# A change to a kernel

A Trainium2 kernel in raw Bass. Each change is traced through the code before it is run; then its result is given, and at the end why.

## The inputs

From the reference program:

~~~python
D_MODEL = 1024
BATCH = 1
SEQ = 512
DEPTH = 1
GDN_HEADS = 4
GDN_HEAD_DIM = 128
GDN_WIDTH = GDN_HEADS * GDN_HEAD_DIM
CONV_WIDTH = 4
CHUNK = 64
SWA_HEADS = 8
SWA_HEAD_DIM = 64
SWA_WIDTH = SWA_HEADS * SWA_HEAD_DIM
DILATED_CONFIGS = ((128, 1), (512, 4), (2048, 16))
BAND_BLOCK = 128
MIX_WIDTH = GDN_WIDTH + SWA_WIDTH
IN_SIZES = (3 * GDN_WIDTH, GDN_WIDTH, GDN_HEADS, GDN_HEADS, SWA_WIDTH, SWA_WIDTH, SWA_WIDTH)
IN_COLS = sum(IN_SIZES)
IN_SPLITS = tuple(int(c) for c in np.cumsum(IN_SIZES)[:-1])
D_FF = 2816
FFN_CONV_WIDTH = 3
RMS_EPS = 1e-6
L2_EPS = 1e-6
SSM_GROUP = 16
SSM_STATE = 64
SSM_WIDTH = D_MODEL // 2
SSM_GROUPS = SSM_WIDTH // SSM_GROUP
HEAD_DIM = 64
N_HEADS = D_MODEL // HEAD_DIM
N_KV = N_HEADS // 4
HPG = N_HEADS // N_KV
ATTN_WIDTH = N_HEADS * HEAD_DIM
KV_WIDTH = N_KV * HEAD_DIM
CMP_BLOCK = 32
CMP_STRIDE = 16
CMP_HIDDEN = 4 * HEAD_DIM
SLC_BLOCK = 64
SLC_TOPK = 16
WINDOW = 512
Q_CHUNK = 64
FORCED_SCORE = 1e4
N_GROUPS = 4
EPS = 1e-6
def setup_inputs(seed=0):
    out = dict(first_inputs(seed))
    for name, value in second_inputs(seed + 1).items():
        if name != "x":
            out[name + "_2"] = value
    return out
def setup_inputs(seed=0):
    import zlib
    import numpy as np
    out = dict(_drawn_inputs(seed))
    spreads = {}
    factors = {'ln1': 2.932,
     'gdn_norm': 5.278,
     'ln2': 3.687,
     'ada_b_2': 3.891,
     'norm1_g_2': 8.0,
     'ssm_lam_re_2': 8.0,
     'ssm_lam_im_2': 5.3,
     'ssm_log_dt_2': 5.835,
     'ssm_b_re_2': 7.019,
     'ssm_b_im_2': 7.405,
     'ssm_c_re_2': 8.0,
     'ssm_c_im_2': 7.351,
     'nsa_cmp_pos_2': 8.0,
     'norm2_g_2': 3.656,
     'moe_b_group_2': 8.0,
     'moe_b_expert_2': 8.0,
     'final_g_2': 2.786}
    for name, (base, spread) in spreads.items():
        noise = np.random.default_rng([zlib.crc32(name.encode()), seed]).standard_normal(out[name].shape)
        drawn = base * np.exp(spread * noise) if base else spread * noise
        out[name] = __import__('jax').numpy.asarray(drawn.astype(out[name].dtype))
    for name, factor in factors.items():
        out[name] = (out[name] * factor).astype(out[name].dtype)
    return out
~~~

## The kernel

This version passes the check below. Parts that the changes do not touch are left out, as marked.

~~~python
import itertools
import math
from contextlib import ExitStack
from dataclasses import dataclass
import numpy as np
import concourse.bass as bass
from concourse import mybir
F32 = mybir.dt.float32
ALU = mybir.AluOpType
ACT = mybir.ActivationFunctionType
AX = mybir.AxisListType.X
NEG = -1e30
# ... lines 13 to 17 left out
NPAIR = NEXP // 2
# ... lines 19 to 22 left out
BASE = 40856
HX_END = BASE + 8192
def layout(items):
    at, n = {}, 0
    for name, *shape in items:
        w = int(np.prod(shape))
        at[name] = (n, shape)
# ... lines 30 to 73 left out
class Signals:
    def __init__(self, nc, ctx, counted, ps):
        self.nc, self.ctx, self.counted, self.ps = nc, ctx, counted, ps
        self.sems, self.n, self.value, self.place = {}, {}, {}, {}
# ... lines 78 to 85 left out
    def at(self, name, *key):
        return self.sem(name), 1 if self.counted is None else self.counted[0][(name, *key)]
# ... lines 88 to 104 left out
    def take(self, key, *until, hold=False, among=tuple(range(8))):
        turn = self.next.get(among, 0)
        while among[turn] in self.held:
            turn = (turn + 1) % len(among)
        b = among[turn]
        self.next[among] = (turn + 1) % len(among)
        for sig in self.out[b]:
            self.pe.wait_ge(*self.s.at(*sig))
        self.out[b] = until
        self.s.place[key] = b
        if hold:
            self.held.add(b)
        return self.ps[:, b, :]
    def drop(self, key):
        self.held.discard(self.s.place[key])
class Memory:
    def __init__(self, nc, ctx):
        self.nc, self.ctx, self.n = nc, ctx, 0
        self.A = ctx.enter_context(nc.sbuf_tensor("arena", [128, BASE], F32))
# ... lines 124 to 131 left out
        hx, units = self.upper(upper, "hx", [128, 2, 8, 512], F32R), self.upper(upper, "units", [128, 4, 2, 512], F32R)
        self.hx = {"in": hx}
# ... lines 134 to 175 left out
    def at(self, o, *shape):
        n = math.prod(shape)
        if o < BASE:
            assert o + n <= BASE, (o, n)
            ap = self.A[:, o:o + n]
        else:
            ap = self.plain[:, o - self.plain_at:o - self.plain_at + n]
        if len(shape) == 2:
            ap = ap.rearrange("p (a b) -> p a b", a=shape[0])
        elif len(shape) == 3:
            ap = ap.rearrange("p (a b c) -> p a b c", a=shape[0], b=shape[1])
        return ap
    def new(self, *shape):
        n = math.prod(shape)
        if self.top < BASE < self.top + n:
            self.top = self.plain_at
        o = self.top
        self.top += n
        assert self.top <= ARENA, self.top
        return self.at(o, *shape)
# ... lines 196 to 215 left out
    def project_views(self):
        p = self.pbase
        self.yT = self.new(8, 512)
# ... lines 219 to 244 left out
    def gdn_views(self):
        o_c = self.pbase + 4096
        self.X_all = self.at(o_c + 4096, 4, 512)
# ... lines 248 to 260 stand in the diff
        assert self.at(self.top, 128).offset == self.bb.offset
        self.Ke, self.O = self.at(BASE, 4, 512), self.at(BASE + 2048, 4, 512)
        self.mt, self.Kd = self.O[:, :, 0:256], self.yT[:, 0:4, :]
        self.PT, self.WT = self.BT[:, :, 0:256], self.QT
        self.S, self.vn, self.Sd = [self.X_all[:, i, :] for i in range(2)], self.X_all[:, 2, :], self.X_all[:, 3, :]
# ... lines 266 to 277 left out
    def mix_views(self):
# ... lines 279 to 300 left out
        assert self.ng_tmp.offset == self.hid[0].offset
        self.gv = self.gates.rearrange("p t (b h) -> p t b h", b=3)
    def nsa_views(self):
# ... lines 304 to 307 left out
        self.nsa_P = [self.at(HX_END + 512 * i, 512) for i in range(4)] + self.nsa_more[0:2] + [self.at(7232, 512), self.fin1]
        self.nsa_T = [self.at(HX_END + 2048 + 512 * i, 512) for i in range(3)] + self.nsa_more[2:]
        self.nsa_st = self.at(HX_END + 3584, 3, 128)
# ... lines 311 to 351 left out
        p, o, new = self.pbase, self.o_att, self.new
# ... lines 353 to 397 left out
def w8(r, n=512):
    return r[:, 0:8 * n].rearrange("p (k n) -> p k n", k=8)
# ... lines 400 to 415 left out
class Piece:
# ... lines 417 to 420 left out
    @property
# ... lines 422 to 450 left out
class Chunk:
    name: str
    load: str
    w: object
    kn: int
    part: str
    tokens: bool
    act: object = None
    ready: tuple = ()
    first: bool = True
# ... lines 461 to 466 stand in the diff
        self.turn = 0
        for c in range(3):
# ... lines 469 to 471 left out
        for n in range(2):
            self.load(f"w_out{n}", I["w_out"][n], 1 + n)
# ... lines 474 to 478 left out
        for n in range(2):
            for i, kn in enumerate((8, 8, 6)):
                self.load(f"down{n}{i}", I["w_down"][3 * n + i][:, 0:kn * 512])
# ... lines 482 to 499 left out
        r = lambda name: m.ring[self.ring[name][0]]
        for c in range(7):
# ... lines 502 to 508 stand in the diff
            for i, kn in enumerate((8, 8, 6)):
                w = r(f"down{n}{i}")[:, 0:kn * 512].rearrange("p (k n) -> p k n", k=kn)
                self.add(Chunk(f"down{n}{i}", f"down{n}{i}", w, kn, "mid", True, m.act[:, 8 * i:8 * i + kn, :],
                               (("gemm_dve", "act", 8 * i + kn - 1),), i == 0, i == 2, f"down{n}"))
        for c in range(6):
            self.add(Chunk(f"w2_{c}", f"w2_{c}", w8(r(f"w2_{c}")), 8, "mid", c == 4))
        self.narrow("wng", "mid")
        w = r("glu")[:, 0:2048].rearrange("p (k n) -> p k n", k=4)
        self.add(Chunk("glu", "glu", w, 4, "late", False, m.uT, (("merge_act", "gelu"),)))
        for c in range(2):
            self.add(Chunk(f"w2_{6 + c}", f"w2_{6 + c}", w8(r(f"w2_{6 + c}")), 8, "late", False))
            self.add(Chunk(f"w2_{8 + c}", f"w2_{8 + c}", w8(r(f"w2_{8 + c}")), 8, "late", False))
            self.add(Chunk(f"nsa_wo{c}", f"nsa_wo{c}", w8(r(f"nsa_wo{c}")), 8, "late", False, m.attT,
                           (("nsa_act", "T", 7),)))
            w = r("ssm_wo").rearrange("p (k n) -> p k n", k=4)[:, :, 512 * c:512 * c + 512]
            self.add(Chunk(f"ssm_wo{c}", "ssm_wo", w, 4, "late", False, m.ssT, (("gemm_dve", "glu", 3),)))
        for n in range(2):
            self.add(Chunk(f"w_out2{n}", f"w_out2{n}", w8(r(f"w_out2{n}")), 8, "late", True, m.mT))
# ... lines 527 to 530 left out
        self.ring[name] = (slot, src)
    def units_of(self, part):
        return sum(p == part for p, _ in self.step_of)
# ... lines 534 to 540 stand in the diff
                    continue
                u = self.units_of(c.part)
                self.unit[c.name, k, kind] = u
                self.step_of[c.part, u] = ("step", c.name, k)
    def halves(self, m, part, u):
        if isinstance(u, tuple):
            return m.hx["mid"][:, 0, u[2], :], m.hx["mid"][:, 1, u[2], :]
# ... lines 548 to 552 left out
    def eviction(self, c, i):
        n = c.name
        if n in ("w_in0", "w_in1", "w_in2"):
            return (("gemm_act", "pad", 4 * int(n[-1]) + i),)
        if n == "w_in3":
            return (("gemm_act", "z", i),)
        if n == "w_in4":
            return (("gemm_act", "qb", i),)
        if n == "w_in5":
            return (("gemm_dve", "kb", i),)
        if n == "w_in6":
            return (("gemm_act", "vb", i),)
        if n.startswith("gu"):
            f = 2 * int(n[2:]) + i % 2
            return (("gemm_act", "fpad", f),) if i < 2 else (("gemm_dve", "act", f),)
        if n.startswith("w_out") or n.startswith("down"):
            return (("gemm_dve", "add", c.acc, i),)
        if n in ("w2_0", "w2_1"):
            return ((("gemm_act", "gemm_dve")[i % 2], "q2", 4 * int(n[-1]) + i),)
        if n == "w2_2":
            return (("gemm_dve", "kvc", i),)
        if n == "w2_3":
            return (("gemm_dve", "kt2", i),)
        if n == "w2_4":
            return (("gemm_act", "vsw", i),)
        if n == "w2_5":
            return ((("gemm_act", "gemm_dve")[i % 2], "u2", i),)
        if n == "glu":
            return (("gemm_act", "glu", i),)
        if n in ("w2_6", "w2_7", "w2_8", "w2_9"):
            return (("gemm_act", "sg", n, i),)
        if n.startswith("nsa_wo"):
            return (("gemm_dve", "ma", int(n[-1]), i),)
        return (("gemm_dve", "ms", int(n[-1]), i),)
def act_program(nc, m, s, p, I):
    a, at, up = nc.scalar, s.at, s.up
# ... lines 589 to 591 left out
        return func(dst, src, ACT.Copy, scale=scale)
    def fence(i):
        a.drain().then_inc(*up("fence_act", i))
        a.wait_ge(*at("fence_pe", i))
        a.wait_ge(*at("fence_dve", i))
        a.wait_ge(*at("fence_pool", i))
# ... lines 598 to 600 left out
    def hi_of(c, k, kind, src):
        u = p.unit[c.name, k, kind]
        if not isinstance(u, tuple) and u >= 4:
            a.wait_ge(*at("gemm_pe", *p.step_of[c.part, u - 4]))
# ... lines 605 to 618 left out
    def units(name, *ks):
        c = p.chunks[name]
        for k in ks:
            hi_of(c, k, "w", c.w[:, k, :])
    def first_gemm(name, n, dst, x, r, hx_hi, ahead=3):
        if ahead:
            units(name, ahead - 1)
# ... lines 626 to 628 left out
        for f in range(8):
            hx_hi(f)
            if f == 0 and not ahead:
# ... lines 632 to 641 stand in the diff
            if name.startswith("w_out2"):
                a.wait_ge(*at("gemm_pool", "mT", k // 4, k % 4))
            if c.act is not None:
                hi_of(c, k, "a", c.act[:, k, :])
            for i in ITEMS[6 if name == "down00" else c.kn].get(k, ()):
                if before:
                    item(before, i)
            if between:
                between(k)
    def narrow(name, n, w, part):
        u = p.unit[name]
        if u >= 4:
            a.wait_ge(*at("gemm_pe", *p.step_of[part, u - 4]))
        copy(m.units[part][:, u % 4, 0, 0:8 * n], w.rearrange("p k n -> p (k n)")).then_inc(*up("gemm_act", "nhi", name))
    def item(name, i):
        c = p.chunks[name]
        b = s.bank(c.acc, i)
# ... lines 659 to 665 stand in the diff
            else:
                a.wait_ge(*at("gemm_dve", "fconv", f, 2))
                func(m.facc[f % 2], m.facc[f % 2], ACT.Silu).then_inc(*up("gemm_act", "fsilu", f))
# ... lines 669 to 675 stand in the diff
                a.wait_ge(*at("gemm_dve", "conv", f - 2, 3))
            copy(m.cpad[f % 2][:, 3:515], b).then_inc(*up("gemm_act", "pad", f))
# ... lines 678 to 804 left out
    def hx_hi(f):
        a.wait_ge(*at("norm_pe", "xt", "ln1", f))
        copy(m.hx["in"][:, 0, f, :], s.bank("hx", "ln1", f), C["ln1"][:, f:f + 1]).then_inc(*up("norm_act", "hi", "ln1", f))
# ... lines 808 to 810 left out
    for c, name in enumerate(WIN):
        if c:
            gemm(name, WIN[c - 1])
# ... lines 814 to 817 left out
    fence(0)
    g = m.g
    G3 = lambda i: g[:, i, :].rearrange("p (t h) -> p t h", t=4)
    def gdn_front():
        ch = Chain(a, s, "gdn_act")
        lb = m.lgt.rearrange("p (t c) -> p t c", t=4)
        a.wait_ge(*at("gdn_dve", "absx"))
        func(G3(0), lb[:, :, 0:4], ACT.Exp, scale=-1.0).then_inc(*up("gdn_act", "expb"))
        ch(func(G3(11), G3(11), ACT.Exp, scale=-1.0))
        func(m.al, C["alog"], ACT.Exp).then_inc(*up("gdn_act", "alog"))
        func(G3(11), G3(11), ACT.Ln, bias=1.0).then_inc(*up("gdn_act", "softplus"))
        for i in range(43):
            yield
            if i == 6:
                a.wait_ge(*at("gdn_dve", "gdiff"))
                func(m.dl.rearrange("p a h -> p (a h)"), s.bank("gdn", "g")[:, 32:64],
                     ACT.Exp).then_inc(*up("gdn_act", "dl"))
                func(g[:, 5, :], g[:, 5, :], ACT.Exp).then_inc(*up("gdn_act", "egl"))
                func(g[:, 3, :], g[:, 2, :], ACT.Exp).then_inc(*up("gdn_act", "eg"))
            t, n = GDN_TURN.get(i - 1, (0, 0))
            if n == 2:
                a.wait_ge(*at("gdn_pe", "qkv", t, 2))
                a.wait_ge(*at("gdn_dve", "beta"))
                for h in range(4):
                    copy(m.Vb[:, t, H4[h]], s.bank("gdn", "qkv", t, 2)[:, H4[h]],
                         g[:, 0, 4 * t + h:4 * t + h + 1]).then_inc(*up("gdn_act", "qkv", t, 2))
            if i == 41:
                root("gqk", m.g[:, 6:8, :].rearrange("p a b -> p (a b)"), m.rs_tmp[:, 0:32])
    run(attention("swa", SWA, m.swa_P, m.swa_T, m.swa_st, m.yT[:, 4:8, :]), (gdn_front(), FRONT_PACE))
    fence(1)
    for t in range(4):
        for n, dst in enumerate((m.KT, m.BT, m.QT, m.DT)):
            a.wait_ge(*at("gdn_pe", "op", t, n))
            copy(dst[:, t, :], s.bank("gdn", "op", t, n)).then_inc(*up("gdn_act", "op", t, n))
    def first_X(t):
        a.wait_ge(*at("gdn_pe", "X", t))
        copy(m.X[:, t, :], s.bank("gdn", "X", t)[:, 0:256]).then_inc(*up("gdn_act", "X", t))
    for t in range(4):
        pv = s.bank("gdn", "decay", t)
        a.wait_ge(*at("gdn_pe", "decay", t))
        for h in range(4):
            ins = func(m.X[:, t, Q4[h]], pv[:, Q4[h]], ACT.Exp, bias=g[:, 12, 4 * t + h:4 * t + h + 1])
            ins.then_inc(*up("gdn_act", "E", t))
# ... lines 861 to 863 left out
    for lv in range(5):
        for t in range(4):
            a.wait_ge(*at("gdn_pe", "Y", lv, t))
# ... lines 867 to 872 stand in the diff
    func(m.rs_tmp[:, 63:64], ones1, ACT.Sqrt)
    for c in range(8):
        t, rows, other = c // 2, H64[c % 2], H64[1 - c % 2]
        if 0 < c < 7:
            for h, q in enumerate(H4):
                a.wait_ge(*at("gdn_dve", "S", c, h // 2))
                copy(m.Sd[:, q], m.S[c % 2][:, q], m.dl[:, c, h:h + 1]).then_inc(*up("gdn_act", "Sd", c, h // 2))
# ... lines 880 to 882 left out
        copy(m.O[rows, t, :], s.bank("gdn", "o", c)[other, :]).then_inc(*up("gdn_act", "O", c))
        if c % 2:
            a.wait_ge(*at("gdn_act", "O", c))
            for h in range(4):
                func(m.osq[:, t, H4[h]], m.O[:, t, H4[h]], ACT.Square,
                     accum_out=g[:, 1, 4 * t + h:4 * t + h + 1]).then_inc(*up("gdn_act", "osq", t, h))
    root("goB", g[:, 1, 12:16], m.rs_tmp[:, 0:4])
# ... lines 890 to 902 stand in the diff
            square("ln2", 0, 0, k - 3, m.x)
    gemm("w_out1", "w_out0", between)
    begin("gu0")
    units("gu0", 0, 1)
    for t in range(4):
        a.wait_ge(*at("gemm_dve", "add", "w_out1", t))
        square("ln2", 0, 1, t, m.x)
    root("ln2", m.r4, m.rs_tmp[:, 0:4])
    def hx_hi(f):
        a.wait_ge(*at("norm_pe", "xt", "ln2", f))
        copy(m.hx["mid"][:, 0, f, :], s.bank("hx", "ln2", f), C["ln2"][:, f:f + 1]).then_inc(*up("norm_act", "hi", "ln2", f))
# ... lines 914 to 916 left out
    for c, name in enumerate(GU):
        if c:
            gemm(name, GU[c - 1])
    for c, name in enumerate(DOWN):
        def between(k):
            if c == 4:
                t, j = divmod(k, 2)
                a.wait_ge(*(at("norm_dve", "xl", 0, t) if j else at("gemm_dve", "add", "down0", t)))
                square("n1", j, 0, t, m.xl if j else m.x)
        gemm(name, None if c else "gu10", between)
# ... lines 927 to 932 left out
    for t in range(4):
        if t < 3:
            a.wait_ge(*at("gemm_dve", "add", "down1", t))
# ... lines 936 to 939 left out
    def hx_hi(f):
        a.wait_ge(*at("norm_dve", "copied", "n1", f))
        copy(m.hx["mid"][:, 0, f, :], m.hx_tmp1[f % 4]).then_inc(*up("norm_act", "hi", "n1", f))
    first_gemm("w2_0", "n1", m.x, m.xl, m.r8, hx_hi)
    for c, name in enumerate(W2):
        def between(k):
# ... lines 946 to 951 left out
        if c:
            gemm(name, W2[c - 1], between)
# ... lines 954 to 959 left out
    a.wait_ge(*at("gemm_dve", "lo", "mid", p.unit["w2_4", 7, "w"]))
# ... lines 961 to 963 left out
    def cmp_gates():
        a.wait_ge(*at("gemm_pe", "rows", "wng"))
# ... lines 966 to 997 left out
    for c, name in enumerate(MERGE):
        def between(k):
# ... lines 1000 to 1002 left out
    def between(k):
# ... lines 1004 to 1008 left out
    def between(k):
        if 3 <= k < 7:
            a.wait_ge(*at("gemm_dve", "add", "w_out20", k - 3))
# ... lines 1012 to 1016 left out
    for t in range(4):
        a.wait_ge(*at("gemm_dve", "add", "w_out21", t))
# ... lines 1019 to 1088 left out
def dve_program(nc, m, s, p):
    v, at, up = nc.vector, s.at, s.up
    K, C, ident, ones = m.K, m.C, m.ident, m.ones
    tt, ts, stt = v.tensor_tensor, v.tensor_scalar, v.scalar_tensor_tensor
    SUB, ADD, MUL = ALU.subtract, ALU.add, ALU.mult
    RND, INV2PI = 12582912.0, 0.15915494309189535
    def fence(i):
        v.drain().then_inc(*up("fence_dve", i))
        v.wait_ge(*at("fence_pe", i))
        v.wait_ge(*at("fence_act", i))
        v.wait_ge(*at("fence_pool", i))
# ... lines 1100 to 1112 left out
    def first_lo(name, n, part, scale, ahead):
        H = m.hx[part]
        for f in range(8):
            v.wait_ge(*at("norm_act", "hi", n, f))
            stt(H[:, 1, f, :], s.bank("hx", n, f), scale[:, f:f + 1], H[:, 0, f, :].bitcast(F32), MUL,
                SUB).then_inc(*up("norm_dve", "lo", n, f))
            units(name, f + ahead)
# ... lines 1120 to 1123 left out
    def units(name, *ks):
        c = p.chunks[name]
        for k in ks:
            if k < 8 and c.lo[k % 2] == "V":
                lo_of(c, k, "w", c.w[:, k, :])
    def lo_of(c, k, kind, src):
        u = p.unit[c.name, k, kind]
# ... lines 1131 to 1139 stand in the diff
                lo_of(c, k, "a", c.act[:, k, :])
            for i in ITEMS[6 if name == "down00" else c.kn].get(k, ()):
                if before:
                    item(before, i)
            if between:
                between(k)
# ... lines 1146 to 1151 left out
    def narrow_out(name, n, tmp):
        v.wait_ge(*at("gemm_pe", "narrow", name))
        v.tensor_copy(tmp[0:n, :], s.bank("narrow", name)[0:n, :]).then_inc(*up("gemm_dve", "narrow", name))
# ... lines 1155 to 1161 stand in the diff
            if i < 2:
                v.wait_ge(*at("gemm_act", "fpad", f))
                for j in range(3):
                    wj = C["fconv"][:, j, f:f + 1]
                    if j == 0:
                        ins = ts(acc, pad[:, 0:512], wj, None, MUL)
                    else:
                        v.wait_ge(*at("gemm_dve", "fconv", f, j - 1))
                        ins = stt(acc, pad[:, j:j + 512], wj, acc, MUL, ADD)
                    ins.then_inc(*up("gemm_dve", "fconv", f, j))
            else:
                v.wait_ge(*at("gemm_act", "fsilu", f))
                tt(m.act[:, f, :], acc, b, MUL).then_inc(*up("gemm_dve", "act", f))
        elif name in ("w_in0", "w_in1", "w_in2"):
            f = 4 * int(name[-1]) + i
            acc, pad = m.cacc[f % 2], m.cpad[f % 2]
# ... lines 1178 to 1180 left out
            for j in range(4):
                wj = C["cqkv"][:, j, f:f + 1]
                if j == 0:
                    ins = ts(acc, pad[:, 0:512], wj, None, MUL)
                else:
                    v.wait_ge(*at("gemm_dve", "conv", f, j - 1))
                    ins = stt(acc, pad[:, j:j + 512], wj, acc, MUL, ADD)
                ins.then_inc(*up("gemm_dve", "conv", f, j))
        elif name in ("w_in5", "w2_3"):
            dst, key = (m.kbT, "kb") if name == "w_in5" else (m.kTs, "kt2")
            v.wait_ge(*at(*done))
            v.tensor_copy(dst[:, i, :], b).then_inc(*up("gemm_dve", key, i))
        elif name.startswith(("w_out", "down")):
            n = int(c.acc[-1])
            x = m.x4 if name.startswith("w_out2") else m.x
            dst = x[:, i, n * 512:(n + 1) * 512]
            v.wait_ge(*at(*done))
            if name == "w_out20":
                tt(b, b, m.grow[:, n * 512:(n + 1) * 512], MUL).then_inc(*up("gemm_dve", "scaled", c.acc, i))
                v.wait_ge(*at("gemm_dve", "scaled", c.acc, i))
            tt(dst, dst, b, ADD).then_inc(*up("gemm_dve", "add", c.acc, i))
        elif name in ("w2_0", "w2_1"):
            if i % 2:
                f = 4 * int(name[-1]) + i
                v.wait_ge(*at(*done))
# ... lines 1206 to 1212 left out
        elif name == "w2_5":
            if i % 2:
                v.wait_ge(*at(*done))
# ... lines 1216 to 1219 left out
        elif name.startswith("nsa_wo"):
            n = int(name[-1])
            v.wait_ge(*at(*done))
# ... lines 1223 to 1226 left out
        elif name.startswith("ssm_wo"):
            n = int(name[-1])
            v.wait_ge(*at(*done))
# ... lines 1230 to 1409 left out
    for c, name in enumerate(WIN):
        def between(k):
# ... lines 1412 to 1420 left out
    v.wait_ge(*at("gemm_pe", "rows", "wba"))
# ... lines 1422 to 1425 left out
    def gdn_front():
# ... lines 1427 to 1433 left out
        for i in range(43):
            yield
            if i == 2:
                v.wait_ge(*at("gdn_act", "softplus"))
# ... lines 1438 to 1447 left out
                v.tensor_copy(g[:, 2, :], b[:, 0:16]).then_inc(*up("gdn_dve", "gcum"))
# ... lines 1449 to 1453 left out
            if n < 2:
                b = s.bank("gdn", "qkv", t, n)
                v.wait_ge(*at("gdn_pe", "qkv", t, n))
                rows = (m.qt, m.kt)[n][:, t, :]
                ch(v.tensor_copy(rows, b), "qkv", t, n)
                ch(tt(m.gjunk[n], rows, rows, MUL))
                v.reduce_sum(g[:, 6 + n, 4 * t:4 * t + 4], hv(m.gjunk[n]), AX).then_inc(*up("gdn_dve", "sums", t, n))
# ... lines 1461 to 1473 left out
    def factors(t):
        for n, (src, fi) in enumerate(((m.kt, 7), (m.kt, 8), (m.qt, 6))):
# ... lines 1476 to 1480 left out
    fence(1)
# ... lines 1482 to 1484 left out
    def rows_R(t):
        v.wait_ge(*at("gdn_pool", "op", t, 3))
# ... lines 1487 to 1489 left out
    for t in range(4):
        v.wait_ge(*at("gdn_pe", "kk", t))
        v.wait_ge(*at("gdn_act", "E", t))
# ... lines 1493 to 1500 left out
    for lv in range(5):
        for t in range(4):
            if lv < 4:
                v.wait_ge(*at("gdn_pe", "dX", lv, t))
# ... lines 1505 to 1510 stand in the diff
            v.wait_ge(*at("gdn_pe", "W", t, c, 3))
            ts(hv(m.WT[:, t, :])[:, :, rows], hv(s.bank("gdn", "W", t, c)[:, 0:256]), -1.0, None,
               MUL).then_inc(*up("gdn_dve", "W", t, c))
    two = [slice(0, 256), slice(256, 512)]
    for c in range(8):
        t, rows = c // 2, H64[c % 2]
        v.wait_ge(*at("gdn_act", "U", t))
# ... lines 1518 to 1521 left out
        for half, q in enumerate(two):
# ... lines 1523 to 1526 left out
            if c:
                v.wait_ge(*at("gdn_act", "Sd", c, half))
# ... lines 1529 to 1532 left out
    v.wait_ge(*at("gdn_act", "osq", 2, 3))
    rstd("goA", g[:, 1, 0:12], g[:, 1, 0:12], 128.0)
    for t in range(3):
        v.wait_ge(*at("gdn_pool", "oz", t))
        tt(hv(m.O[:, t, :]), hv(m.O[:, t, :]), fac(1, t), MUL).then_inc(*up("gdn_dve", "on", t))
    v.wait_ge(*at("gdn_act", "osq", 3, 3))
    rstd("goB", g[:, 1, 12:16], g[:, 1, 12:16], 128.0)
# ... lines 1540 to 1550 stand in the diff
    for i in range(4):
        item("w_out1", i)
    ch = Chain(v, s, "norm_dve")
# ... lines 1554 to 1557 left out
    first_lo("gu0", "ln2", "mid", C["ln2"], 2)
# ... lines 1559 to 1570 left out
    for c, name in enumerate(GU):
        def between(k):
            if c and k >= 4:
                ada(c - 1, k - 4)
        if c:
            gemm(name, GU[c - 1], between)
    def times_lnf(h, t):
        q = slice(512 * h, 512 * h + 512)
        v.wait_ge(*at("dma_lnf"))
        v.wait_ge(*at("gemm_dve", "add", f"down{h}", t))
        tt(m.xl[:, t, q], m.x[:, t, q], m.lnf[:, q], MUL).then_inc(*up("norm_dve", "xl", h, t))
    for c, name in enumerate(DOWN):
        def between(k):
# ... lines 1584 to 1594 left out
        gemm(name, {0: "gu10", 3: "down02"}.get(c), between)
# ... lines 1596 to 1625 left out
    v.wait_ge(*at("gemm_pe", "step", "w2_0", 7))
# ... lines 1627 to 1634 left out
    for c, name in enumerate(W2):
        def between(k):
# ... lines 1637 to 1720 left out
    def between(k):
# ... lines 1722 to 1726 left out
    def between(k):
# ... lines 1728 to 1804 left out
    for i in range(NPAIR):
        d, last = i // 2, i == NPAIR - 1
# ... lines 1807 to 1845 left out
    at, up, K = s.at, s.up, m.K
# ... lines 1847 to 1922 left out
def pool_program(nc, m, s, p, I):
    g, at, up = nc.gpsimd, s.at, s.up
    K = m.K
    tt, ts = g.tensor_tensor, g.tensor_scalar
    SUB, ADD, MUL = ALU.subtract, ALU.add, ALU.mult
    def fence(i):
        g.drain().then_inc(*up("fence_pool", i))
        g.wait_ge(*at("fence_pe", i))
        g.wait_ge(*at("fence_act", i))
        g.wait_ge(*at("fence_dve", i))
    fill = Chain(g, s, "fill_pool")
    def gemm(name):
        c = p.chunks[name]
        U = m.units[c.part]
        for k in range(1, c.kn, 2):
            u = p.unit[name, k, "w"]
            g.wait_ge(*at("gemm_act", "hi", c.part, u))
            tt(U[:, u % 4, 1, :], c.w[:, k, :], U[:, u % 4, 0, :].bitcast(F32),
               SUB).then_inc(*up("gemm_pool", "lo", c.part, u))
    def attention(kind, turns, P, st, gate, before={}):
        for j in range(turns.nu):
            if j in before:
                before[j]()
# ... lines 1946 to 1954 left out
    fence(0)
    attention("swa", SWA, m.swa_P, m.swa_st, lambda piece, j: None)
    fence(1)
    fac = lambda i, t: bc(m.g[:, i, 4 * t:4 * t + 4].unsqueeze(2), 4, 128)
    g.wait_ge(*at("gdn_dve", "facs"))
    for t in range(4):
        if t >= 2:
            g.wait_ge(*at("gdn_pe", "op", t - 2, 3))
        tt(m.gtmp[(4 * t + 3) % 8], hv(m.qt[:, t, :]), fac(11, t), MUL).then_inc(*up("gdn_pool", "op", t, 3))
    for lv in range(5):
        for t in range(4):
            if lv:
                g.wait_ge(*at("gdn_pe", "Y", lv - 1, t))
            else:
                g.wait_ge(*at("gdn_dve", "AT", t))
            tt(hv(m.mt[:, t, :]), hv(m.AT[:, t, :]), bc(K["mb"][:, lv, :].unsqueeze(1), 4, 64),
               MUL).then_inc(*up("gdn_pool", "mt", lv, t))
        for t in range(4):
            if lv == 0:
                tt(hv(m.Ke[:, t, :]), hv(m.kt[:, t, :]), fac(9, t), MUL).then_inc(*up("gdn_pool", "Ke", t))
            if lv == 1:
                tt(hv(m.Kd[:, t, :]), hv(m.kt[:, t, :]), fac(10, t), MUL).then_inc(*up("gdn_pool", "Kd", t))
# ... lines 1977 to 1983 stand in the diff
        g.wait_ge(*at("cmp_pe", "h", 1, 1))
        fill(g.memset(m.T, 0.0), "T")
# ... lines 1986 to 1988 left out
    fence(16)
# ... lines 1990 to 1994 left out
    g.wait_ge(*at("gemm_pe", "step", "w_out21", 7 - LASTK))
# ... lines 1996 to 2010 left out
    def weights(dst, rows, idx, h, last, sem, key):
        g.indirect_dma_start(out=dst, out_offset=None, in_=rows, in_offset=off(idx[:, h:h + 1]), bounds_check=last,
# ... lines 2013 to 2061 left out
            if i < NPAIR - 2:
                scatter(NPAIR + d - 1, more_of(d - 1))
LATE = (NBLK - 2, NBLK - 1)
# ... lines 2065 to 2070 stand in the diff
CMP_GELU, SSM_SIN = (4, 5), 4
CMP_KEYS, CMP_VALUES = 7, 9
CMP_S, CMP_SCORES, CMP_EXP = (7, 8, 13, 14), (8, 9, 14, 15), (9, 10, 15, 16)
# ... lines 2074 to 2081 left out
def pe_program(nc, m, s, p):
    pe, at, up = nc.tensor, s.at, s.up
    K, C, ident, ones = m.K, m.C, m.ident, m.ones
    banks = Banks(pe, s, m.PS)
    take, drop = banks.take, banks.drop
# ... lines 2087 to 2094 left out
    def fill(n, among=tuple(range(8))):
        b = take(("fill", next(fill_at)), among=among)
        for _ in range(n):
            pe.matmul(b[:, 0:256], ones, m.cst[:, 0:256], start=True, stop=True)
    def fence(i, filled=0):
        pe.drain().then_inc(*up("fence_pe", i))
        if filled:
            fill(filled)
        pe.wait_ge(*at("fence_act", i))
        pe.wait_ge(*at("fence_dve", i))
        pe.wait_ge(*at("fence_pool", i))
    def hx_tile(n, src, f, copied, among=tuple(range(8))):
# ... lines 2107 to 2111 left out
        b = take(("hx", n, f), ("norm_dve", "copied" if copied else "lo", n, f), among=among)
# ... lines 2113 to 2115 left out
    def first_gemm(name, n, src, copied, part="mid"):
        hx_tile(n, src, 0, copied)
        hx_tile(n, src, 1, copied)
        def ahead(k):
            if k + 2 < 8:
                hx_tile(n, src, k + 2, copied, tuple(b for b in range(8) if b not in banks.held))
# ... lines 2122 to 2132 stand in the diff
            wh, wl = p.halves(m, c.part, wu)
            pe.wait_ge(*at("gemm_pool" if c.lo[k % 2] == "G" else "gemm_dve", "lo", c.part, wu))
            if c.act is None:
                wait_hx(hx[0], k)
                ah, al = m.hx[hx[1]][:, 0, k, :], m.hx[hx[1]][:, 1, k, :]
            else:
                au = p.unit[name, k, "a"]
                pe.wait_ge(*at("gemm_dve", "lo", c.part, au))
                ah, al = p.halves(m, c.part, au)
# ... lines 2142 to 2152 stand in the diff
            for i in range(4):
                ins = products(i, k, *ops)
            ins.then_inc(*up("gemm_pe", "step", name, k))
        if whole < c.kn:
            if ahead:
                for k in range(whole, c.kn):
                    ahead(k)
            ops = [operands(k) for k in range(whole, c.kn)]
            for i in range(4):
                for k in range(whole, c.kn):
                    ins = products(i, k, *ops[k - whole])
                ins.then_inc(*up("gemm_pe", "tile", name, i))
                if i == 3:
                    for k in range(whole, c.kn):
# ... lines 2167 to 2173 stand in the diff
        U, u = m.units[p_part[name]], p.unit[name] % 4
        H = m.hx[hx[1]]
# ... lines 2176 to 2178 left out
        for k in range(8):
            q = slice(n * k, n * k + n)
            wait_hx(hx[0], k)
# ... lines 2182 to 2184 left out
        ins.then_inc(*up("gemm_pe", "narrow", name))
    def narrow_rows(name, n, tmp):
# ... lines 2187 to 2190 left out
        ins.then_inc(*up("gemm_pe", "rows", name))
    p_part = {"wba": "in", "wng": "mid"}
    def attention(kind, turns, operands, P, T, Q, ON_PT, O, last=None):
        nu = turns.nu
        for i in range(nu + TAIL):
            if i < nu and i % 2 == 0:
                made = turns.pieces[i // 2]
                bs = [take((kind, "qk", i + half), (kind + "_dve", "min", i + half, made[-1].col), among=Q) for half in range(2)]
                for piece in made:
                    q, k, _ = operands(piece)
                    for half, rows in enumerate(H64):
                        ins = pe.matmul(bs[half][:, piece.col:piece.col + piece.n], q[rows, H4[piece.tile]], k[rows, 0:piece.n],
# ... lines 2203 to 2208 left out
            if 0 <= j < nu:
                b = take((kind, "pt", j), (copier(kind, j), "pt", j), among=ON_PT)
# ... lines 2211 to 2215 left out
            if 0 <= j < nu and j % 2:
                for h in turns.opens[j // 2]:
                    take((kind, "o", h), (kind + "_act", "T", h), among=O)
# ... lines 2219 to 2357 left out
    for t in range(4):
        for n in range(4):
            b = take(("gdn", "op", t, n), ("gdn_act", "op", t, n))
            pe.wait_ge(*at("gdn_pool" if n == 3 else "gdn_dve", "op", t, n))
# ... lines 2362 to 2364 left out
    for t in range(4):
# ... lines 2366 to 2373 left out
        pe.wait_ge(*at("gdn_act", "op", t, 3))
# ... lines 2375 to 2383 left out
    for lv in range(5):
        for t in range(4):
            b = take(("gdn", "Y", lv, t), ("gdn_act", "Y", lv, t))
            pe.wait_ge(*at("gdn_pool", "mt", lv, t))
            if lv:
                pe.wait_ge(*at("gdn_dve", "XT", lv - 1, t))
            else:
                pe.wait_ge(*at("gdn_act", "X", t))
            ins = blocks(b, m.mt, m.X, t)
            ins.then_inc(*up("gdn_pe", "Y", lv, t))
        for t in range(4):
            b = take(("gdn", "dXT", lv, t), ("gdn_dve", "XT", lv, t))
            pe.wait_ge(*at("gdn_act", "Y", lv, t))
            ins = blocks(b, m.Y, m.XT, t)
            ins.then_inc(*up("gdn_pe", "dXT", lv, t))
            if lv < 4:
                b = take(("gdn", "dX", lv, t), ("gdn_dve", "Xn", lv, t))
                ins = blocks(b, m.XT, m.Y, t)
                ins.then_inc(*up("gdn_pe", "dX", lv, t))
    pe.wait_ge(*at("gdn_pool", "Kd", 3))
    for t in range(4):
        b = take(("gdn", "U", t), ("gdn_act", "U", t))
# ... lines 2406 to 2410 left out
        bs = [take(("gdn", "W", t, c), ("gdn_dve", "W", t, c)) for c in range(2)]
        for h, q in enumerate(H4):
            for c, rows in enumerate(H64):
                pe.matmul(bs[c][:, Q4[h]], m.Ke[rows, t, q], m.XT[rows, t, Q4[h]], start=True,
                          stop=True).then_inc(*up("gdn_pe", "W", t, c, h))
    for c in range(8):
# ... lines 2417 to 2419 left out
        S, vn = m.S[c % 2], m.vn if c else m.U[:, 0, :]
        pe.wait_ge(*at("gdn_dve", "W", t, c % 2))
        pe.wait_ge(*at("gdn_act", "U", t))
        ob = take(("gdn", "o", c), ("gdn_act", "O", c))
# ... lines 2424 to 2441 left out
    ybs = [take(("gdn", "yT", f), ("gdn_act", "yT", f)) for f in range(4)]
    for t in range(3):
        pe.wait_ge(*at("gdn_dve", "on", t))
        for f in range(4):
# ... lines 2446 to 2460 stand in the diff
        else:
            fill(10)
            first_gemm(name, "ln2", m.xs1, False)
    for c, name in enumerate(DOWN):
        gemm(name)
    fill(14)
    first_gemm(W2[0], "n1", m.x, True)
    for name in W2[1:]:
        gemm(name, ("n1", "mid"))
    narrow("wng", 48, ("n1", "mid"))
    def cmp_hidden(kv, hh):
# ... lines 2472 to 2475 left out
        b = take(("cmp", "h", kv, hh), ("cmp_act", "hid", kv, hh), among=(3, 4, 6, 7))
# ... lines 2477 to 2481 left out
    def cmp_out(kv):
        b = take(("cmp", "o", kv), ("cmp_dve", "o", kv), among=(6 + kv,))
# ... lines 2484 to 2493 left out
    def cmp_scores(t):
        if t == 0:
            pe.wait_ge(*at("cmp_dve", "o", 0))
        bs = [take(("cmp", "s", t, par), ("cmp_dve", "s", t, par), among=(5, 6) if t < 2 else (6, 7)) for par in range(2)]
        for b in bs:
            pe.matmul(b[:, 0:256].rearrange("p (h n) -> p h n", h=8), ident, bc(K["cmpm"][:, t, :].unsqueeze(1), 8, 32),
                      start=True, stop=False)
        for a in range(2):
            for hp in range(4):
                n0 = 128 * a + 32 * hp
                for par, rows in enumerate(H64):
                    ins = pe.matmul(bs[par][:, n0:n0 + 32], qv(8 * a + 4 * par + hp)[:, H4[t]], m.kcT[rows, a, :],
# ... lines 2506 to 2508 left out
    def cmp_pt(t):
        b = take(("cmp", "pt", t), ("cmp_act", "pt", t), among=(7, 6))
# ... lines 2511 to 2550 left out
    def router_T(h, t, engine):
        b = take(("rx", h, t), (engine, "xt", h, t), among=free[0:3])
        pe.wait_ge(*at("gemm_dve", "add", f"w_out2{h}", t))
# ... lines 2554 to 2565 left out
    def ahead(k):
# ... lines 2567 to 2571 left out
    def after(i):
# ... lines 2573 to 2703 left out
def run(main, *sides):
    turn, live = 0, [(main, 0, 1, 1), *((part, *pace) for part, pace in sides)]
    while live:
        for thread in tuple(live):
# ... lines 2708 to 2714 left out
def sp_program(nc, m, s, p, I, out):
    sp, at, up = nc.sync, s.at, s.up
    before = {}
    def fence(i):
        sp.wait_ge(*at("fence_pe", i))
        sp.wait_ge(*at("fence_act", i))
        sp.wait_ge(*at("fence_dve", i))
        sp.wait_ge(*at("fence_pool", i))
    def read(name):
# ... lines 2724 to 2726 left out
            sp.wait_ge(*at("cmp_pe", "h", int(name[3:]), 1))
        elif name.startswith("moe"):
# ... lines 2729 to 2735 stand in the diff
        slot, src = p.ring[name]
        if slot in before:
            read(before[slot])
        before[slot] = name
# ... lines 2740 to 2756 left out
    for name in p.ring:
        if name == "gu0":
            sp.wait_ge(*at("gdn_dve", "on", 3))
        if name == "glu":
            for f in range(4):
                place_T(f)
            fence(16)
            before.clear()
# ... lines 2765 to 2796 left out
def lay_out(w):
    f = lambda n: np.asarray(w[n], np.float32)
    def chunks(m, kt=None):
# ... lines 2800 to 2810 left out
    order = []
# ... lines 2812 to 2825 left out
        for i, kn in enumerate((8, 8, 6)):
# ... lines 2827 to 2878 left out
        I = {n[3:]: nc.dram_tensor(n, a.shape, F32, kind="ExternalInput").ap() for n, a in arrays.items()}
# ... lines 2880 to 2885 left out
~~~

## The check

Each version is built for the chip and then run in the instruction-level simulator with its race detector on. The run must end, and the outputs must be finite and agree with the reference within bounds. A version can fail by a data race, a semaphore race, a deadlock, NaN or inf, wrong values, a read of memory that it has not written, or a refusal by the build. The simulator fills memory that was never written with NaN and refuses most reads of bytes that still belong to an earlier tile.

## Change 1, to the kernel above

~~~diff
--- before.py
+++ after.py
@@ -248,13 +248,14 @@
         self.AT, self.XT, self.X = (self.at(o_c + 2048 * i, 4, 512)[:, :, 0:256] for i in range(3))
         self.gtmp = [self.at(o_c + 512 * i, 4, 128) for i in range(8)]
         o = self.swa_end
-        self.qt, self.kt = self.at(o, 4, 512), self.at(o + 2048, 4, 512)
+        assert o + 512 <= HX_END
+        self.qt, self.kt = self.at(0, 4, 512), self.at(2048, 4, 512)
         self.Y, self.osq, self.U = self.qt[:, :, 0:256], self.qt, self.kt
         self.Vb = self.at(3 * SLOT + 2048, 4, 512)
         self.top = self.mark1
         self.g = self.new(13, 16)
         self.dl, self.al, self.gm = self.new(8, 4), self.new(4), self.new(4, 2, 4)
-        self.gjunk = [self.new(512), self.at(o + 4096, 512)]
+        self.gjunk = [self.new(512), self.at(o, 512)]
         self.lgt = self.bb[:, 0:32]
         self.top = o_c + 6144
         self.KT, self.BT, self.QT, self.DT = (self.new(4, 512) for _ in range(4))
@@ -461,6 +462,10 @@
     last: bool = True
     acc: str = ""
     lo: str = "VV"
+    order: tuple = ()
+    @property
+    def ks(self):
+        return self.order or tuple(range(self.kn))
 class Plan:
     def __init__(self, m, I):
         self.chunks, self.ring, self.unit, self.step_of = {}, {}, {}, {}
@@ -502,7 +507,8 @@
             self.add(Chunk(f"w_in{c}", f"w_in{c}", w8(r(f"w_in{c}")), 8, "in", c in (3, 6)))
         self.narrow("wba", "in")
         for n in range(2):
-            self.add(Chunk(f"w_out{n}", f"w_out{n}", w8(r(f"w_out{n}")), 8, "mid", True, m.yT))
+            self.add(Chunk(f"w_out{n}", f"w_out{n}", w8(r(f"w_out{n}")), 8, "mid", True, m.yT,
+                           order=() if n else SIDES[0] + SIDES[1]))
         for c in range(11):
             self.add(Chunk(f"gu{c}", f"gu{c}", w8(r(f"gu{c}")), 8, "mid", False, lo="VG"))
         for n in range(2):
@@ -534,7 +540,7 @@
     def add(self, c):
         c.acc = c.acc or c.name
         self.chunks[c.name] = c
-        for k in range(c.kn):
+        for k in c.ks:
             for kind in ("w", "a") if c.act is not None else ("w",):
                 if c.name in LAST and k >= c.kn - LASTK:
                     self.unit[c.name, k, kind] = ("spare", c.name, 2 + 2 * (k - c.kn + LASTK) + (kind == "a"))
@@ -632,10 +638,10 @@
                 begin(name)
             if f + ahead < 8:
                 units(name, f + ahead)
-    def gemm(name, before=None, between=None):
+    def gemm(name, before=None, between=None, ks=None):
         c = p.chunks[name]
         begin(name)
-        for k in range(c.kn):
+        for k in ks or c.ks:
             if name == "w_out21":
                 a.wait_ge(*at("gemm_dve", "gained", k))
             hi_of(c, k, "w", c.w[:, k, :])
@@ -659,7 +665,7 @@
         if name in GU:
             f = 2 * int(name[2:]) + i % 2
             if i < 2:
-                a.wait_ge(*at("gemm_pe", "step", name, c.kn - 1))
+                a.wait_ge(*at("gemm_pe", "step", name, c.ks[-1]))
                 if f >= 2:
                     a.wait_ge(*at("gemm_dve", "fconv", f - 2, 2))
                 copy(m.fpad[f % 2][:, 2:514], b).then_inc(*up("gemm_act", "fpad", f))
@@ -669,7 +675,7 @@
             return
         if name in ("w_in5", "w2_3") or name.startswith(("w_out", "down", "nsa_wo", "ssm_wo")):
             return
-        a.wait_ge(*at("gemm_pe", "step", name, c.kn - 1))
+        a.wait_ge(*at("gemm_pe", "step", name, c.ks[-1]))
         if name in ("w_in0", "w_in1", "w_in2"):
             f = 4 * int(name[-1]) + i
             if f >= 2:
@@ -867,6 +873,8 @@
             if lv:
                 a.wait_ge(*at("gdn_pe", "dX", lv - 1, t))
             copy(m.Y[:, t, :], s.bank("gdn", "Y", lv, t)[:, 0:256]).then_inc(*up("gdn_act", "Y", lv, t))
+        if lv in (1, 2):
+            gemm("w_out0", ks=SIDES[0][lv - 1:lv])
     for t in range(4):
         a.wait_ge(*at("gdn_pe", "U", t))
         copy(m.U[:, t, :], s.bank("gdn", "U", t)).then_inc(*up("gdn_act", "U", t))
@@ -890,13 +898,19 @@
     for f in range(4):
         a.wait_ge(*at("gdn_pe", "yT", f))
         copy(m.yT[:, f, 0:384], s.bank("gdn", "yT", f)[:, 0:384], C["gdn"][:, 0:1]).then_inc(*up("gdn_act", "yT", f))
+    gemm("w_out0", ks=(6,))
     a.wait_ge(*at("gdn_pe", "yL", 0))
     copy(m.yT[:, 0:2, 384:512], s.bank("gdn", "yL", 0)[:, 0:256].rearrange("p (f k) -> p f k", f=2),
          C["gdn"][:, 0:1]).then_inc(*up("gdn_act", "yL", 0))
-    fence(9)
+    gemm("w_out0", ks=(7,))
+    a.wait_ge(*at("gdn_pe", "yL", 1))
+    a.wait_ge(*at("gdn_dve", "on", 3))
+    a.wait_ge(*at("gdn_pool", "oz", 2))
     a.dma_start(m.x, x_v).then_inc(*up("dma_x", by=16))
     a.dma_start(m.crow, I["crow"]).then_inc(*up("dma_c", by=16))
-    gemm("w_out0")
+    a.wait_ge(*at("gdn_act", "yL", 0))
+    a.wait_ge(*at("gdn_dve", "yL", 1))
+    gemm("w_out0", ks=SIDES[1])
     def between(k):
         if 3 <= k < 7:
             a.wait_ge(*at("gemm_dve", "add", "w_out0", k - 3))
@@ -1131,9 +1145,9 @@
         v.wait_ge(*at("gemm_act", "hi", c.part, u))
         hi, lo = p.halves(m, c.part, u)
         tt(lo, src, hi.bitcast(F32), SUB).then_inc(*up("gemm_dve", "lo", c.part, u))
-    def gemm(name, before=None, between=None):
+    def gemm(name, before=None, between=None, ks=None):
         c = p.chunks[name]
-        for k in range(c.kn):
+        for k in ks or c.ks:
             if c.lo[k % 2] == "V":
                 lo_of(c, k, "w", c.w[:, k, :])
             if c.act is not None:
@@ -1155,7 +1169,7 @@
     def item(name, i):
         c = p.chunks[name]
         b = s.bank(c.acc, i)
-        done = ("gemm_pe", "tile", name, i) if name in LAST else ("gemm_pe", "step", name, c.kn - 1)
+        done = ("gemm_pe", "tile", name, i) if name in LAST else ("gemm_pe", "step", name, c.ks[-1])
         if name in GU:
             f = 2 * int(name[2:]) + i % 2
             acc, pad = m.facc[f % 2], m.fpad[f % 2]
@@ -1505,6 +1519,8 @@
                 tt(m.X[:, t, :], m.X[:, t, :], s.bank("gdn", "dX", lv, t)[:, 0:256], SUB).then_inc(*up("gdn_dve", "Xn", lv, t))
             v.wait_ge(*at("gdn_pe", "dXT", lv, t))
             tt(m.XT[:, t, :], m.XT[:, t, :], s.bank("gdn", "dXT", lv, t)[:, 0:256], SUB).then_inc(*up("gdn_dve", "XT", lv, t))
+        if lv in (1, 2):
+            gemm("w_out0", ks=SIDES[0][lv - 1:lv])
     v.wait_ge(*at("gdn_pe", "Y", 4, 3))
     for t in range(4):
         for c, rows in enumerate(H64):
@@ -1540,11 +1556,11 @@
     for h, q in enumerate(H4):
         ins = stt(m.O[:, 3, q], m.O[:, 3, q], g[:, 1, 12 + h:13 + h], m.z[:, 3, q], MUL, MUL)
     ins.then_inc(*up("gdn_dve", "on", 3))
+    gemm("w_out0", ks=(6,))
     v.wait_ge(*at("gdn_pe", "yL", 1))
     ts(m.yT[:, 2:4, 384:512], s.bank("gdn", "yL", 1)[:, 0:256].rearrange("p (f k) -> p f k", f=2),
        C["gdn"][:, 0:1], None, MUL).then_inc(*up("gdn_dve", "yL", 1))
-    fence(9)
-    gemm("w_out0")
+    gemm("w_out0", ks=(7,) + SIDES[1])
     v.wait_ge(*at("dma_x"))
     gemm("w_out1", "w_out0")
     units("gu0", 0, 1)
@@ -1977,7 +1993,6 @@
     for t in range(3):
         g.wait_ge(*at("gdn_act", "osq", t, 3))
         tt(m.O[:, t, :], m.O[:, t, :], m.z[:, t, :], MUL).then_inc(*up("gdn_pool", "oz", t))
-    fence(9)
     for name in GU:
         gemm(name)
     def ssm_zeros():
@@ -2065,6 +2080,7 @@
 TILES = [(0, 0), (1, 0), (0, 1), (1, 1), (2, 0), (2, 1), (3, 0), (3, 1)]
 def y_in(m, p, t):
     return m.ring[p.ring[f"moe{2 * NPAIR - 4 + t // 2}"][0]][:, 2048 * (t % 2):2048 * (t % 2) + 2048]
+SIDES = ((4, 5, 6, 7), (0, 1, 2, 3))
 LAST, LASTK = ("w_out1", "down12", "w_out21"), 3
 CMP_ROUNDS = 20
 CMP_HIDDEN, CMP_ROWS, CMP_O = (0, 2, 4, 5), 0, 6
@@ -2122,11 +2138,12 @@
         gemm(name, (n, part), ahead)
     def wait_hx(n, k):
         pe.wait_ge(*at("norm_dve", "lo", n, k))
-    def gemm(name, hx=None, ahead=None, after=None):
+    def gemm(name, hx=None, ahead=None, after=None, ks=None, among=tuple(range(8))):
         c = p.chunks[name]
-        if c.first:
+        ks = ks or c.ks
+        if c.first and ks[0] == c.ks[0]:
             for i in range(4):
-                take((c.acc, i), *p.eviction(c, i), hold=True)
+                take((c.acc, i), *p.eviction(c, i), hold=True, among=among)
         bs = [s.bank_now(c.acc, i) for i in range(4)]
         def operands(k):
             wu = p.unit[name, k, "w"]
@@ -2142,11 +2159,11 @@
             return (ah, al, wh, wl) if c.tokens else (wh, wl, ah, al)
         def products(i, k, sh, sl, mh, ml):
             q = H4[i]
-            pe.matmul(bs[i], sh[:, q], mh, start=c.first and k == 0, stop=False)
+            pe.matmul(bs[i], sh[:, q], mh, start=c.first and k == c.ks[0], stop=False)
             pe.matmul(bs[i], sh[:, q], ml, start=False, stop=False)
-            return pe.matmul(bs[i], sl[:, q], mh, start=False, stop=c.last and k == c.kn - 1)
+            return pe.matmul(bs[i], sl[:, q], mh, start=False, stop=c.last and k == c.ks[-1])
         whole = c.kn - (LASTK if name in LAST else 0)
-        for k in range(whole):
+        for k in ks[0:whole]:
             if ahead:
                 ahead(k)
             ops = operands(k)
@@ -2167,7 +2184,7 @@
                         up("gemm_pe", "step", name, k, by=0)
                 if after:
                     after(i)
-        if c.last:
+        if c.last and ks[-1] == c.ks[-1]:
             for i in range(4):
                 drop((c.acc, i))
     def narrow(name, n, hx):
@@ -2446,15 +2463,16 @@
             ins = tp(ybs[f][:, H4[t]], m.O[:, t, H4[f]])
             if t == 2:
                 ins.then_inc(*up("gdn_pe", "yT", f))
+    gemm("w_out0", ks=(4, 5))
     pe.wait_ge(*at("gdn_dve", "on", 3))
     for half in range(2):
         yl = take(("gdn", "yL", half), (("gdn_act", "gdn_dve")[half], "yL", half))
         for f in range(2):
             ins = tp(yl[:, H4[f]], m.O[:, 3, H4[2 * half + f]])
         ins.then_inc(*up("gdn_pe", "yL", half))
-    fence(9, 7)
-    gemm("w_out0")
-    gemm("w_out1")
+    gemm("w_out0", ks=(6, 7))
+    gemm("w_out0", ks=SIDES[1])
+    gemm("w_out1", among=tuple(b for b in range(8) if b not in [s.place["w_out0", i] for i in range(4)]))
     for c, name in enumerate(GU):
         if c:
             gemm(name, ("ln2", "mid"))
@@ -2729,7 +2747,7 @@
             sp.wait_ge(*at("moe_pe", "gu", int(name[3:]) // 2))
         else:
             c = p.chunks["ssm_wo1" if name == "ssm_wo" else name]
-            for k in (c.kn - 2, c.kn - 1):
+            for k in c.ks[-2:]:
                 u = p.unit[c.name, k, "w"]
                 sp.wait_ge(*at("gemm_pool" if c.lo[k % 2] == "G" else "gemm_dve", "lo", c.part, u))
     def load(name):
~~~

### Trace

1. The hunks in order.
- gdn_views: `qt`, `kt` go from `swa_end` to words 0..2047 and 2048..4095; their aliases `Y`, `osq`, `U` follow. `gjunk[1]` goes to `o`, with `assert o + 512 <= HX_END`.
- Chunk: new field `order` and property `ks`. Plan: `w_out0` gets order 4,5,6,7,0,1,2,3, and `add` numbers units in that order.
- ACT: gemm gains `ks`; item waits name `c.ks[-1]`; pieces k=4 and 5 run after lv 1 and 2, k=6 and 7 around yL 0, and 0..3 last. `fence(9)` becomes explicit waits before the `m.x` and `m.crow` DMAs.
- DVE: the same split, no fence 9. Pool: fence 9 goes.
- PE: gemm gains `ks` and `among`; start, stop, take and drop follow `c.ks`. `w_out0` runs as (4,5), (6,7), (0..3); `w_out1` takes the four other banks; fence 9 with its fill goes.
- SP: `read` waits on `c.ks[-2:]`.

2. Unit numbers. Each k of `w_out0` takes two, weight then activation: k=4 gets 0,1; k=5 gets 2,3; k=6 gets 4,5; k=7 gets 6,7; k=0 gets 8,9; k=3 gets 14,15. `w_out0` is the first "mid" chunk added, so units 0..3 need no PE wait. Unit 4 waits `step_of["mid", 0]`, which is step 4. Unit 6 waits step 5, unit 8 waits step 6, and unit 16 (`w_out1`, k=0) waits the step of unit 12, k=2. PE emits steps 4,5,6,7,0,1,2,3, the same order, so the counts rise monotonically.

3. Do the calls on the three engines match? `SIDES[0][lv - 1:lv]` is (4,) at lv 1 and (5,) at lv 2. ACT then issues (6,), (7,), (0,1,2,3). DVE issues (4,), (5,), (6,), then `(7,) + SIDES[1]`. PE issues (4,5), (6,7), (0..3). Each k occurs once per engine, in the order of `c.ks`.

4. Is the early activation data there? k=4..7 reads `yT[:, 4:8]`, the output of the swa attention, which ends before `fence(1)`. The GDN scratch `Kd = self.yT[:, 0:4, :]` uses only tiles 0..3, which the split leaves for last. The weights of `w_out0` load into slot 1, ahead of SP's wait at "gu0". The body of `begin` is left out.

5. Do the early writes hit live GDN data? The units are allocated just after `hx`, so they plausibly start at HX_END; how "mid" maps is left out. `Ke` and `O` end at BASE+4096, below HX_END = BASE+8192. The old `qt`, `kt`, `gjunk` ran to `swa_end`+4608 and could enter the units; now only `gjunk[1]` stays there, and the assert keeps it below HX_END. It is used before `fence(1)`.

6. Is slot 0 free for `qt` and `kt`? `w8` reads 4096 words, so the new views match a 4096-word slot 0 if SLOT is 4096; SLOT itself is left out. The first writer is DVE's `rows` copy in `gdn_front`, after `fence(0)`, when the w_in products have ended. `w_out0` and `w_out1` load into slots 1 and 2. The next printed load is gu0, and SP first does `sp.wait_ge(*at("gdn_dve", "on", 3))`. The last use of `osq` is ACT osq(3,3), which DVE waits for before `on 3`; `U` is consumed in the c loop before that. Every later load follows that wait on SP. The w_in slot lines are left out, but nothing printed reloads slot 0 earlier.

7. Can the interleaving deadlock at lv 1? ACT issues Y(1,0..3), then hi units 0,1 without a PE wait. DVE does its XT subtractions, which need PE dXT(1,t), which needs ACT Y(1,t), already issued. DVE then waits hi 0. No edge leads back. lv 2 is the same with units 2,3.

8. The tail. PE finishes yT for t=0..2 and then takes four banks for `w_out0`. With the yT banks at T..T+3, the rotating pointer gives T+4..T+7. Their `until` events belong to earlier GDN evictions, which ACT and DVE issue before the stage DVE is in. PE runs steps 4 and 5 with los 0..3 long made. ACT's hi 4,5 wait step 4, and DVE, past `on 3`, waits them. PE next waits `on 3` and takes T and T+1 for yL, whose prior readers are ACT yT 0 and yT 1. ACT's hi 6,7 need step 5, already issued. DVE's yL 1 precedes its lo 7, while PE produces yL 1 before step 6. ACT waits PE yL 1 and then DVE yL 1, neither of which needs a later ACT instruction. All the waits resolve.

9. Do k=0..3 read finished yT? ACT waits its own yL 0 and DVE's yL 1 before `SIDES[1]`; its earlier yT copies precede yL 0 on a queue the Trainium skill (ScalarE/VectorE queues, PSUM page) calls strict FIFO. DVE's lo waits ACT's hi of the same unit, so it inherits both writers, its own yL 1 included.

10. Accumulation. The Trainium skill on PSUM says `first_mm` clears the bits of the whole bank over the written quadrants. `start` is true only at k == `c.ks[0]` = 4, once per held bank. The yL transposes between steps 5 and 6 go to T and T+1, never a held bank. `stop` comes at k=3, and so does drop; (4,5) and (6,7) end at 5 and 7 and drop nothing; (6,7) and (0..3) retake nothing.

11. `w_out1` banks. `s.place["w_out0", i]` is the key that `take` stored, so `among` is T..T+3 sorted. Their `until` entries are yT, ACT yL 0 and DVE yL 1, which are all waited for. `w_out0` banks stay intact until DVE's adds. Afterwards the all-bank pointer is T+2: the gu0 fill waits for an add of `w_out1`, which DVE issues without needing gu0. hx tiles go to T+3 and T+4 and gu0 to T+5, T+6, T+7 and T, whose evictions are adds as well. An `ahead` tile k+2 may wait for lo of k+1, which needs gu0 units up to k+3 on ACT and so only step k-1. No cycle.

12. Is the x DMA safe without the fence? Its issuer waits PE yL 1 (all O transposes), DVE on 3 (the last O, z and g use) and Pool oz 2. ACT's last O read, osq(3,3), is behind on 3. Work possibly still in flight touches yT, units, the ring slots, PSUM and `C["gdn"]`, all live later. The addresses of `x` and `crow` are left out. The spare units of `w_out1` write `hx["mid"]` after ACT passed these waits, so O under them would be dead too. DVE still waits `dma_x`.

13. Pool and SP. Pool's gu0 lo waits `gemm_act` hi of its unit, which carries the PE step. SP's read of `w_out0` waits the weight los of k=2 and 3, the last made in the new order. Items of `w_out0` wait step 3, the last emitted. For `w_out1` and the rest `ks` is range(kn), so `ks[0:5]` and the tile part keep their meaning, and `order`, added as the last field, leaves the down chunks' positional arguments alone.

14. Weighing. No fault follows from the printed lines. The riskiest new access is the early write of the mid units while GDN works, closed by the move of `qt`/`kt` and the assert on `gjunk[1]`; next is slot 0, closed by `fence(0)` and SP's wait on `on 3`. What remains is layout in left-out lines. The forecast is a pass.

Verdict before the run: it passes the check (chance of passing: 82 in 100).

### Result

The version passed the check. It also gave the right result on a Trainium2 chip.

## Why change 1 passed

A near version failed with a data race:

~~~text
RaceCondition: Single-core race (core 0)
READ(arena) without proper synchronization with prior op WRITE(arena) which is Activation instruction #313, but this READ is only synchronized with Activation instructions through #312.
Prior Instruction I-1035 : ACT Activation wait:S[gdn_pe]>=206 out=[dt.float32@arena_set+21745:[[40856, 128], [512, 2], [1, 128]]] in=[dt.float32@banks_set+1024:[[4096, 128], [1, 256]], 0, dt.float32@arena_set+19942:[[40856, 128], [1, 1]], 0] func=ActivationFunctionType.Copy  update:S[gdn_act]++1
[cut]
~~~

From that version to this one:

~~~diff
--- before.py
+++ after.py
@@ -909,4 +909,5 @@
     a.dma_start(m.x, x_v).then_inc(*up("dma_x", by=16))
     a.dma_start(m.crow, I["crow"]).then_inc(*up("dma_c", by=16))
+    a.wait_ge(*at("gdn_act", "yL", 0))
     a.wait_ge(*at("gdn_dve", "yL", 1))
     gemm("w_out0", ks=SIDES[1])
@@ -2138,10 +2139,10 @@
     def wait_hx(n, k):
         pe.wait_ge(*at("norm_dve", "lo", n, k))
-    def gemm(name, hx=None, ahead=None, after=None, ks=None):
+    def gemm(name, hx=None, ahead=None, after=None, ks=None, among=tuple(range(8))):
         c = p.chunks[name]
         ks = ks or c.ks
         if c.first and ks[0] == c.ks[0]:
             for i in range(4):
-                take((c.acc, i), *p.eviction(c, i), hold=True)
+                take((c.acc, i), *p.eviction(c, i), hold=True, among=among)
         bs = [s.bank_now(c.acc, i) for i in range(4)]
         def operands(k):
@@ -2472,5 +2473,5 @@
     gemm("w_out0", ks=(6, 7))
     gemm("w_out0", ks=SIDES[1])
-    gemm("w_out1")
+    gemm("w_out1", among=tuple(b for b in range(8) if b not in [s.place["w_out0", i] for i in range(4)]))
     for c, name in enumerate(GU):
         if c:
~~~

The weakest place is ACT's second half of `w_out0`. ACT writes `m.yT[:, 0:2, 384:512]` in the `yL` 0 copy and soon reads `c.act[:, k, :]`, that is `yT`, in `hi_of` for k=0. Writer and reader share an engine, and queue order does not make the write visible. The Trainium skill on VectorE measures stale same-engine reads, with one ScalarE case (an accumulator output used as the next `scale`). The message names an ACT write, and if the reader is ACT too, as argued below, the checker enforces the rule on ACT.

In the kernel before the change, `fence(9)` stood between them with `a.drain()`. The change removes it and puts `a.wait_ge(*at("gdn_act", "yL", 0))` before `gemm("w_out0", ks=SIDES[1])`. DVE's low parts wait for ACT's high parts, so they inherit it.

The near version lacked that line. Its message names ACT's Copy I-1035, `out` with `[512, 2], [1, 128]` and `in` with `[1, 256]`: the shape of the `yL` 0 copy, instruction #313. The read was ordered only through #312. The reader is cut off; it is likely ACT's high-part copy of `yT` tile 0. Its wait on DVE's `yL` 1 covers another half and orders nothing against `yL` 0. The `among` edits choose banks and do not touch this arena access.

The trace in hindsight. The forecast was right. Step 9 decided the access that raced in the near version: it names ACT's wait on its own `yL` 0 and DVE's inheritance through the high part. It calls the queue "strict FIFO" only to place the earlier `yT` copies before `yL` 0; the near run shows that queue order without the wait fails. Step 14 ranked the early unit writes and slot 0 as riskiest and left out this wait.

One clause of step 11 is false: DVE's `units("gu0", 0, 1)` stands before the `w_out1` items, so the adds do wait for ACT's high part of gu0's first weight unit. That part needs no gu0 product on PE, so the step's conclusion of no cycle stands. Unit numbers, banks T to T+7 and step order recount as stated. Step 5 ("plausibly start at HX_END"), step 6 (SLOT and the w_in slots) and step 12 (addresses of `x` and `crow`) rested on left-out lines. The pass and the correct chip result settle those doubts for this version as run.

To carry over. When a full fence with a drain is removed, look for reads whose writer is on the same engine as well as on others, and require a wait that covers that writer or an explicit drain, since a wait on another engine's half does not cover it unless what that engine had itself waited for covers the writer, directly or by inheritance.
